# A change to a kernel

A Trainium2 kernel in raw Bass. Each change is traced through the code before it is run; then its result is given, and at the end why.

## The inputs

From the reference program:

~~~python
D_MODEL = 1024
BATCH = 1
SEQ = 512
DEPTH = 1
HG_WIDTH = D_MODEL // 2
HG_HEAD_DIM = 128
HG_HEADS = HG_WIDTH // HG_HEAD_DIM
ML_WIDTH = D_MODEL - HG_WIDTH
ML_V_DIM = 128
ML_HEADS = ML_WIDTH // ML_V_DIM
ML_QK_DIM = ML_V_DIM // 2
D_MIX = HG_WIDTH + ML_WIDTH
CONV_WIDTH = 4
D_FF = 2816
CHUNK = 64
EPS = 1e-6
SPLIT_SIZES = (HG_WIDTH, HG_WIDTH, HG_WIDTH, HG_WIDTH,
               ML_HEADS * ML_QK_DIM, ML_HEADS * ML_QK_DIM,
               ML_WIDTH, ML_WIDTH,
               ML_HEADS, ML_HEADS)
D_IN = 4 * HG_WIDTH + 2 * ML_HEADS * ML_QK_DIM + 2 * ML_WIDTH + 2 * ML_HEADS
DEPTH_2 = 2
MEM_LEN = 256
SGU_BLOCK = 128
A_GROUPS = 4
A_WIDTH = D_MODEL // 2
A_GROUP_DIM = A_WIDTH // A_GROUPS
POOL_WINDOWS = (2, 4, 8, 16)
B_WIDTH = D_MODEL // 2
B_GROUP_DIM = B_WIDTH // len(POOL_WINDOWS)
C_WIDTH = D_MODEL
CONV_K = 3
XATTN_HEADS = 4
XATTN_HEAD_DIM = D_MODEL // XATTN_HEADS
D_FF_2 = ((8 * D_MODEL // 3 + 127) // 128) * 128
FFN_CONV_K = 3
LN_EPS = 1e-5
def setup_inputs(seed=0):
    out = dict(first_inputs(seed))
    for name, value in second_inputs(seed + 1).items():
        if name != "x":
            out[name + "_2"] = value
    return out
def setup_inputs(seed=0):
    import zlib
    import numpy as np
    out = dict(_drawn_inputs(seed))
    spreads = {}
    factors = {'conv_b': 4.13,
     'sgu_ln_g_2': 6.784,
     'sgu_ln_b_2': 24.619,
     'sgu_b_2': 3.022,
     'ffn_conv_b_2': 8.0,
     'pool_scale_2': 3.492}
    for name, (base, spread) in spreads.items():
        noise = np.random.default_rng([zlib.crc32(name.encode()), seed]).standard_normal(out[name].shape)
        drawn = base * np.exp(spread * noise) if base else spread * noise
        out[name] = __import__('jax').numpy.asarray(drawn.astype(out[name].dtype))
    for name, factor in factors.items():
        out[name] = (out[name] * factor).astype(out[name].dtype)
    return out
~~~

## The kernel

This version passes the check below. Parts that the changes do not touch are left out, as marked.

~~~python
import concourse.bass as bass
from concourse import mybir
from contextlib import ExitStack
P = 128
T = 512
D = 1024
KD = D // P
FF = 2816
KF = FF // P
MEM = 256
NT = T // P
HEADS = 4
# ... lines 13 to 16 left out
SLOTS = 4
SEVEN0, SEVEN1 = 3, KF
SEVENS = [range(SEVEN0, SEVEN1)] * 4
# ... lines 20 to 36 left out
TURN0 = {n: NT * i for i, n in enumerate(["start"] + OUTS)}
RMS_FIRST = {n: NT * i for i, n in enumerate(["down0", "mixout", "down1"])}
RMS_SECOND = {n: NT * i for i, n in enumerate(["start", "down0", "mixout"])}
LN0 = {n: NT * i for i, n in enumerate(["about", "wo0", "down2", "cout", "wo1", "down3"])}
ROWS = ["down0", "mixout", "down1", "about", "wo0", "down2", "cout", "wo1", "down3"]
# ... lines 42 to 44 left out
for _name, _n in VECTORS:
    VCOL[_name] = _c
# ... lines 47 to 52 stand in the diff
    V, S, G = nc.vector, nc.scalar, nc.gpsimd
    ctx = ExitStack()
    with ctx:
        KB = 1024
        BASE = 1152
        X0 = 107 * KB
        slab = ctx.enter_context(nc.sbuf_tensor("slab", [P, 57040], f32))
        def at(name, shape, dt, off):
            return nc.alloc_sbuf_tensor_at(name, shape, dt, offset=BASE + int(off))
# ... lines 62 to 69 stand in the diff
        C0 = X0 + 112 * KB + 512
        ident = at("ident", [P, P], f32, C0)
        ones = at("ones", [P, P], f32, C0 + 512)
        vec = at("vec", [P, N_VEC], f32, C0 + 1024)
        C1 = C0 + 1024 + (N_VEC * 4 + 31) // 32 * 32
        small = at("small", [P, 8], f32, C1)
        eps6, eps5, one, primed, eps24 = (small[:, n:n + 1] for n in range(5))
        stat = at("stat", [P, NT, 8], f32, C1 + 32)
        bnl = at("bnl", [P, NT, 12], f32, C1 + 160)
        tri = at("tri", [P, 2, P], f32, C1 + 352)
        A0 = 0
        def arena(name, shape, dt, kb):
            return at(name, shape, dt, A0 + kb * KB)
        h32 = arena("h32", [P, KF, T], f32, 0)
        gate_t = [arena(f"gate_t{n}", [P, T], f32, kb) for n, kb in enumerate((44, 48))]
# ... lines 85 to 101 stand in the diff
        xn = arena("xn", [P, 2, D], f32, 8)
        junk = arena("junk", [P, D], f32, 16)
# ... lines 104 to 125 left out
        wg_hi = arena("wg_hi", [P, KD, P], f32r, 84)
        wg_lo = arena("wg_lo", [P, KD, P], f32r, 88)
# ... lines 128 to 149 left out
        PAD = 16
# ... lines 151 to 160 left out
        yc = arena("yc", [P, KD, T], f32, 8)
# ... lines 162 to 169 stand in the diff
        v_lo = arena("v_lo", [P, 2, D], f32r, 96.5)
        q_hi = arena("q_hi", [P, 4, T], f32r, 8.125)
        q_lo = arena("q_lo", [P, 4, T], f32r, 16.125)
        pe_at = arena("pe_at", [P, 2, NT, MEM], f32, 24.25)
# ... lines 174 to 182 left out
        w_loaded = [sem(f"w_loaded{s}") for s in range(SLOTS)]
        w_hi_done = sem("w_hi_done")
        w_split = sem("w_split")
        gemm_done = sem("gemm_done")
# ... lines 187 to 223 left out
        h_high = sem("h_high")
# ... lines 225 to 227 left out
        t_sum = sem("t_sum")
        t_high = sem("t_high")
        t_split = sem("t_split")
# ... lines 231 to 236 left out
        product_done = sem("product_done")
# ... lines 238 to 240 left out
        SIG = {n: sem(n) for n in """gate_rows_mm c_columns_mm mlstm_m_mm mlstm_scores_mm mlstm_num_mm mlstm_den cum_decay_mm
            rows_taken hgrn_taken hgate_in q_decayed mgate_raw
            keys_transposed rest_decay_mm state_add_mm level_scores_mm hgrn_out_mm attn_scores_mm probs_transposed
            attn_out_mm spatial_mm pool_mm mlstm_weight mlstm_square mlstm_rms gate_w_hi
            lb_sigmoid mconv_start mqk_ready f_row_log mlstm_v exp_neg_m
            mlstm_gate hgrn_input logf_ready cum_decay keys_fm rest_decay q_decay
# ... lines 247 to 291 left out
        UP_GEN = ("start", "mixout", "wo0", "wo1")
# ... lines 293 to 322 left out
        def stage(u):
            return slice(2 * (u % SLOTS), 2 * (u % SLOTS) + 2)
        def block_b(t, k, n):
            return t[:, 4 * k:4 * k + 4, n * 256:n * 256 + 256]
# ... lines 327 to 332 left out
            return t[:, :, :].rearrange("p h (n two c) -> p (h n) two c", two=2, c=hs)
# ... lines 334 to 342 stand in the diff
            return bank[:, b:b + 2, :].rearrange("p b (k c) -> p (b k) c", c=P)
        def turn_bank(name, t):
            return 4 + 2 * (t % 2) if name in ("about", "cout") else 2 * t
        block = ctx.enter_context(nc.Block())
        @block.sync
        def _(sp):
            def stream(phase, first=0, last=None):
                for u in range(first, UNITS[phase] if last is None else last):
                    g = U0[phase] + u
                    if g >= SLOTS:
                        sp.wait_ge(*unit_used(g - SLOTS))
                    sp.dma_start(raw[:, g % SLOTS, :], a["w_full"][g]).then_inc(w_loaded[g % SLOTS], 16)
            def gain_rows(stage, n=2):
                sp.dma_start(rows_ab[:, 0:n, :], a["rows"][ROWS.index(stage), :, 0:n, :]).then_inc(rows_in, 16)
# ... lines 357 to 369 left out
            sp.wait_ge(gemm_done, gemm_at("up0", SEVEN1 - 1))
# ... lines 371 to 383 left out
            sp.wait_ge(gemm_done, gemm_at("up1", SEVEN1 - 1))
# ... lines 385 to 402 left out
            sp.wait_ge(gemm_done, gemm_at("up2", SEVEN1 - 1))
# ... lines 404 to 406 left out
            sp.dma_start(mem_raw[:, :, :], a["mem"]).then_inc(mem_in, 16)
            stream("cin", 4, 8)
            sp.wait_ge(a_lo_tok, TURN0["down2"] + NT)
# ... lines 410 to 413 left out
            sp.wait_ge(a_lo_tok, TURN0["cout"] + NT)
# ... lines 415 to 419 left out
            sp.wait_ge(gemm_done, gemm_at("up3", SEVEN1 - 1))
# ... lines 421 to 431 left out
        def _(gp):
            def low_odd(gen, src, hi=a_hi, lo=a_lo):
                for k in (5, 7, 1, 3) if gen == "about" else (1, 3, 5, 7):
                    gp.wait_ge(a_hi_k, hi_at(gen, k))
                    G.tensor_tensor(lo[:, k, :], src(k), hi[:, k, :], ALU.subtract).then_inc(a_odd, 1)
            def rest_weight_sums(f, u):
                j, w = NTH_SEVEN[f, u], raw[:, (U0[f"up{f}"] + u) % SLOTS, :]
                s2, s4 = s23_raw[:, j % 2, 0:QS], s4_raw[:, j % 2, :]
                gp.wait_ge(first_sum, j + 1)
                at = list(SEVENS[f]).index(u)
                if at >= 2:
                    gp.wait_ge(gemm_done, gemm_at(f"up{f}", SEVENS[f][at - 2], 0))
                G.tensor_tensor(s2, w[:, 2 * QS:3 * QS], w[:, 0:QS], ALU.subtract).then_inc(second_sum, 1)
                gp.wait_ge(second_sum, j + 1)
                G.tensor_tensor(s4, w[:, QS:2 * QS], s2, ALU.subtract).then_inc(rest_sums, 1)
# ... lines 447 to 453 stand in the diff
                    rest_weight_sums(f, u)
            up(0)
            for l, hs in enumerate(LEVELS):
# ... lines 457 to 467 left out
                G.tensor_tensor(d[:, :, 0, :], mid, g[:, :, 0, :], ALU.subtract).then_inc(SIG["level_diff"], 1)
            gp.wait_ge(SIG["q_decay"], 1)
            gp.wait_ge(SIG["hgrn_input"], 6)
            G.tensor_tensor(q_dec[:, :, :], q_dec[:, :, :], q_fm[:, :, :], ALU.mult).then_inc(SIG["q_decayed"], 1)
            low_odd("mixout", lambda k: hgate[:, k, :] if k < HEADS else mgate[:, k - HEADS, :], m_hi, m_lo)
            up(1)
            low_odd("about", lambda k: ug[:, k, :] if k < 4 else pool[1][:, k - 4, PAD:PAD + T])
            low_odd("wo0", lambda k: o32[:, k % 2, :], o_hi, o_lo)
            up(2)
            low_odd("cout", lambda k: yc[:, k, :], y_hi, y_lo)
            low_odd("wo1", lambda k: o32[:, k % 2, :], o_hi, o_lo)
            up(3)
# ... lines 480 to 493 stand in the diff
                        last = mm(bank[:, b + m, cols], w[:, s, c0:c0 + P], act_in[:, k, cols],
                                  start=(k == 0 and j == 0), stop=(k == KD - 1 and j == 2))
                return last
            def feature_units(name, first, last):
                for u in range(first, last):
                    pe.wait_ge(w_split, U0[name] + u + 1)
                    bank_wait(name, u)
                    for m in range(2):
                        feature_tile(name, u, m, slice(0, T)).then_inc(gemm_done, 1)
            def product(b, weights, c0, moving, first):
                (w, low), (m_high, m_low) = weights, moving
                for k in range(KD // 2):
                    for i, (st, mv) in enumerate(((w, m_high), (low, m_high), (w, m_low))):
# ... lines 507 to 522 stand in the diff
                w = w_hi[:, s, :], w_lo[:, s, :]
                s23 = s23_hi[:, j % 2, :], s23_lo[:, j % 2, :]
                s4 = s4_hi[:, j % 2, :], s4_lo[:, j % 2, :]
                run_starts = first_of_run(f, u)
                pe.wait_ge(w_split, U0[name] + u + 1)
# ... lines 528 to 554 stand in the diff
                    if is_seven(f, u):
                        seven_unit(f, u)
# ... lines 557 to 559 left out
                    for m in range(2):
                        feature_tile(name, u, m, slice(0, T), up_bank(f, u)).then_inc(gemm_done, 1)
            def head_units(name, gen):
                early, late = slice(0, T // 2), slice(T // 2, T)
                pe.wait_ge(a_lo_tok, TURN0[gen] + 2)
# ... lines 565 to 575 left out
                turn(gen, 3)
                feature_tile(name, 1, 1, early)
                pe.wait_ge(a_lo_tok, TURN0[gen] + NT)
                for u in range(2):
                    for m in range(2):
                        feature_tile(name, u, m, late).then_inc(gemm_done, 1)
            def token_tile(name, u, t):
# ... lines 583 to 589 stand in the diff
            def token_units(name, first, last):
                for u in range(first, last):
                    pe.wait_ge(w_split, U0[name] + u + 1)
                    bank_wait(name, u)
                    for m in range(2):
                        token_tile(name, u, 2 * m)
                        token_tile(name, u, 2 * m + 1).then_inc(gemm_done, 1)
            def turn(gen, t):
                src = x if gen not in RMS_SECOND else xn
                row = t if gen not in RMS_SECOND else t % 2
                b = turn_bank(gen, t)
                pe.wait_ge(x_tok, TURN0[gen] + t + 1)
                if gen in ("about", "cout"):
                    pe.wait_ge(y_taken, Y0[gen] + NT)
                    if t >= 2:
                        pe.wait_ge(a_lo_tok, TURN0[gen] + t - 1)
# ... lines 606 to 608 left out
            def rows_part(name, u, t, acts, k_of, first, last):
                s = (U0[name] + u) % SLOTS
                hi, lo = acts
                for r in range(2):
                    k = k_of(u) + r
                    for n in range(2):
                        c0 = r * D + n * T
                        for j, (w, act_in) in enumerate(((w_hi, hi), (w_lo, hi), (w_hi, lo))):
                            done = mm(bank[:, 2 * t + n, :], act_in[:, k, tok(t)], w[:, s, c0:c0 + T],
                                      start=(first and r == 0 and j == 0), stop=(last and r == 1 and j == 2))
                return done
# ... lines 620 to 626 stand in the diff
                    for t in (0, 1, 3, 2):
                        if u == 0 and t == 0:
# ... lines 629 to 646 left out
                    part(n - 1, t).then_inc(y_done, 1)
                if name == "down3":
# ... lines 649 to 654 stand in the diff
                        for r in range(2):
                            for j, (w, act_in) in enumerate(((w_hi, h_hi), (w_lo, h_hi), (w_hi, h_lo))):
                                c0 = r * D + half * T
                                last = mm(bank[:, 2 * t + half, :], act_in[:, 2 * (u % SLOTS) + r, tok(t)], w[:, s, c0:c0 + T],
                                          start=False, stop=(u == n - 1 and r == 1 and j == 2))
                    last.then_inc(half_done if half == 0 else y_done, 1)
            def mix_out(name):
# ... lines 662 to 669 stand in the diff
                    pe.wait_ge(a_hi_k, hi_at(name, k + 1))
                    pe.wait_ge(*low_at(name, k))
                    pe.wait_ge(*low_at(name, k + 1))
                order = (2, 3, 0, 1) if name == "cout" else (0, 1, 2, 3)
                for n, half in enumerate((order[:2], order[2:])):
                    for u in range(2):
                        if n == 0:
                            ready(u)
                        for t in half:
                            if u == 0 and t == half[0]:
                                if name == "cout" and n == 1:
                                    pe.wait_ge(*freed("cin", 11))
                                elif name == "about":
                                    pe.wait_ge(*(freed("ab", 5) if n == 0 else (SIG["ab_ya"], 4)))
# ... lines 684 to 696 left out
            def piece(u, m):
                if m == 0:
                    pe.wait_ge(w_split, U0["mixin"] + u + 1)
                    bank_wait("mixin", u)
                if u in (2, 3, 8, 9):
                    token_tile("mixin", u, 2 * m)
                    token_tile("mixin", u, 2 * m + 1).then_inc(gemm_done, 1)
                else:
                    feature_tile("mixin", u, m, slice(0, T)).then_inc(gemm_done, 1)
            def mlstm_rows():
# ... lines 707 to 713 stand in the diff
            def mlstm_columns():
                pe.wait_ge(SIG["exp_neg_m"], 1)
                pe.wait_ge(SIG["c_row"], 1)
                pe.wait_ge(*freed("mixin", 9))
# ... lines 718 to 821 left out
            def mixer():
# ... lines 823 to 825 left out
                    token_tile("mixin", u, 0)
                    if u:
                        turn("down0", 3)
                    token_tile("mixin", u, 1)
# ... lines 830 to 834 left out
                        last = token_tile("mixin", u, t)
# ... lines 836 to 895 left out
                pe.wait_ge(*freed("mixin", 12))
                pe.wait_ge(*freed("mixin", 13))
# ... lines 898 to 922 left out
                part(3, 3).then_inc(y_done, 1)
# ... lines 924 to 929 stand in the diff
                pe.wait_ge(w_split, U0[phase] + u + 1)
                bank_wait(phase, u)
                for m in range(2):
                    for k in range(KD):
                        for j, (w, src) in enumerate(((w_hi, mem_hi), (w_hi, mem_lo), (w_lo, mem_hi))):
# ... lines 935 to 941 left out
                    last.then_inc(gemm_done, 1)
            def attention(layer):
                qn, wn = f"q{layer}", f"wo{layer}"
                a0 = 4 * layer
                def queries(u, m):
# ... lines 947 to 952 left out
                    feature_tile(qn, u, m, slice(0, T), 0).then_inc(gemm_done, 1)
# ... lines 954 to 1086 left out
        def _(act):
# ... lines 1088 to 1093 left out
            def split_upto(g):
                for u in range(split_to[0], min(g + 1, N_UNITS)):
                    act.wait_ge(w_loaded[u % SLOTS], 16 * (u // SLOTS + 1))
                    if unit_of(u) is not None:
                        act.wait_ge(first_sum, unit_of(u) + 1)
                    S.activation(w_hi[:, u % SLOTS, :], raw[:, u % SLOTS, :], ACT.Copy).then_inc(w_hi_done, 1)
# ... lines 1100 to 1120 left out
            def take_turned(gen, t):
                act.wait_ge(turned, TURN0[gen] + t + 1)
                S.activation(high_of(gen)[:, :, tok(t)], pair(turn_bank(gen, t)), ACT.Copy).then_inc(a_hi_tok, 1)
            def high_sums(f, u):
# ... lines 1125 to 1128 left out
                S.activation(s4_hi[:, j % 2, :], s4_raw[:, j % 2, :], ACT.Copy).then_inc(s_high, 1)
            def copy_a11b11(f, u):
                act.wait_ge(*hidden_at(f, u - 2))
                act.wait_ge(*product_at(f, u, "A11 B11"))
                S.activation(gate_t[u % 2][:, 0:256], bank[:, up_bank(f, u), 0:256], ACT.Copy).then_inc(copied, 1)
            def copy_s1t1(f, u):
                act.wait_ge(*product_at(f, u, "S1 T1"))
                S.activation(h32[:, u, 256:512], bank[:, up_bank(f, u) + 1, 0:256], ACT.Copy).then_inc(copied, 1)
            def copy_u(f, u):
                act.wait_ge(*product_at(f, u, "S2 T2"))
                S.activation(gate_t[u % 2][:, 256:512], bank[:, up_bank(f, u), 0:256], ACT.Copy).then_inc(copied, 1)
# ... lines 1140 to 1146 stand in the diff
                vc = VCOL["ffn_conv_w_2"] + 3 * KF * (f - 2)
                vb = VCOL["ffn_conv_b_2"] + KF * (f - 2)
                for n in range(KF):
# ... lines 1150 to 1157 left out
                    else:
                        act.wait_ge(gemm_done, gemm_at(name, n, 0))
# ... lines 1160 to 1177 left out
                    if n < 2:
# ... lines 1179 to 1185 stand in the diff
                        hidden_high(f, n - KF + 2)
# ... lines 1187 to 1299 left out
            def hgrn_input(u):
                act.wait_ge(gemm_done, gemm_at("mixin", u))
                if u < 2:
                    ins = S.activation(sigm[:, u, :, :], tokens(u), ACT.Sigmoid)
                elif u < 4:
                    ins = S.activation(v_tm[:, :, (u - 2) * 256:(u - 1) * 256], tokens(u), ACT.Copy)
                else:
                    ins = S.activation(q_fm[:, 2 * u - 8:2 * u - 6, :], bank[:, 2 * (u % 2):2 * (u % 2) + 2, :], ACT.Silu)
# ... lines 1308 to 1457 left out
            ab = U0["ab"]
            split_upto(ab + 3)
            for u in (0, 1):
                act.wait_ge(gemm_done, gemm_at("ab", u))
                S.activation(pool[0][:, 2 * u:2 * u + 2, PAD:PAD + T], bank[:, 2 * u:2 * u + 2, :],
                             ACT.Copy).then_inc(SIG["pool_in"], 1)
            for u in (2, 3):
                split_upto(ab + u + 2)
                b = 2 * (u % 2)
                act.wait_ge(gemm_done, gemm_at("ab", u))
# ... lines 1468 to 1470 left out
            act.wait_ge(SIG["sgu_stats"], 4)
# ... lines 1472 to 1478 stand in the diff
                S.activation(ug[:, 2 * (u - 4):2 * (u - 4) + 2, :], bank[:, 2 * (u % 2):2 * (u % 2) + 2, :],
                             ACT.Gelu_apprx_tanh).then_inc(SIG["sgu_u"], 1)
            for k in (4, 5, 6, 7, 0, 1, 2, 3):
                act.wait_ge(*((SIG["ab_ya"], k + 1) if k < 4 else (SIG["ab_yb"], k - 3)))
                src = ug[:, k, :] if k < 4 else pool[1][:, k - 4, PAD:PAD + T]
                S.activation(a_hi[:, k, :], src, ACT.Copy).then_inc(a_hi_k, 1)
            for layer in range(2):
                if layer == 1:
                    ci, cw = U0["cin"], VCOL["c_conv_w_2"]
                    for u in range(12):
                        split_upto(ci + u + 2)
                        if 1 <= u <= 8:
                            act.wait_ge(SIG["c_product"], u)
                            S.activation(yc[:, u - 1, :], ch[:, (u - 1) % 2, :], ACT.Copy,
                                         scale=vec[:, cw + 15 + u:cw + 16 + u]).then_inc(SIG["c_conv_start"], 1)
                        if u < 8:
                            b = 2 * (u % 2)
                            act.wait_ge(gemm_done, gemm_at("cin", u, 0))
                            if u >= 2:
                                act.wait_ge(SIG["c_product"], u - 2 + 1)
# ... lines 1499 to 1505 stand in the diff
                                S.activation(y_hi[:, k, :], yc[:, k, :], ACT.Copy).then_inc(a_hi_k, 1)
                end = ("about", "cout")[layer]
                kv = U0[f"kv{layer}"]
                def mem_out(u):
                    act.wait_ge(gemm_done, gemm_at(f"kv{layer}", u))
                    S.activation(kv_part(u, k_hi, v_hi), bank[:, 2 * (u % 2):2 * (u % 2) + 2, 0:MEM], ACT.Copy).then_inc(SIG["mem_kv"], 1)
# ... lines 1512 to 1520 left out
                q0 = U0[f"q{layer}"]
                w0 = U0[f"wo{layer}"]
                def queries_out(u, m):
                    act.wait_ge(gemm_done, gemm_at(f"q{layer}", u, m))
                    if u >= 2:
                        act.wait_ge(SIG["attn_scores_mm"], 4 * layer + u - 1)
                    S.activation(q_hi[:, 2 * (u % 2) + m, :], bank[:, m, :], ACT.Copy).then_inc(SIG["attn_q"], 1)
# ... lines 1528 to 1537 left out
                def transposed(g):
                    act.wait_ge(SIG["probs_transposed"], 4 * layer + g + 1)
                    S.activation(p_hi[:, g % 2, :, :], bank[:, 6:8, :], ACT.Copy).then_inc(SIG["probs_t"], 1)
                def out_high(g):
                    act.wait_ge(SIG["attn_o32"], 4 * layer + g + 1)
                    for d in range(2):
                        S.activation(o_hi[:, 2 * g + d, :], o32[:, d, :], ACT.Copy).then_inc(a_hi_k, 1)
# ... lines 1545 to 1574 left out
        def _(dve):
# ... lines 1576 to 1625 left out
            def last_ln(name):
                t = NT - 1
                halves = slice(0, T), slice(T, D)
                for n, cols in enumerate(halves):
                    dve.wait_ge(*((y_done, Y0[name] + NT) if n else (half_done, 1)))
                    link(V.scalar_tensor_tensor(x[:, t, cols], x[:, t, cols], ALPHA, bank[:, 2 * t + n, :], ALU.mult, ALU.add))
                    ins = V.bn_stats(bnl[:, t, 6 * n:6 * n + 6], x[:, t, cols])
# ... lines 1633 to 1635 left out
                for cols in halves:
                    ins = V.scalar_tensor_tensor(ln_u[:, t % 2, cols], x[:, t, cols], stat[:, t, 0:1], rows_ab[:, 0, cols],
# ... lines 1638 to 1644 left out
            def low_turned(gen, t):
                dve.wait_ge(a_hi_tok, TURN0[gen] + t + 1)
                V.tensor_tensor(low_of(gen)[:, :, tok(t)], pair(turn_bank(gen, t)), high_of(gen)[:, :, tok(t)],
                                ALU.subtract).then_inc(a_lo_tok, 1)
            def token_sums(f, which):
                def late(k):
                    return bank[:, 4 + k:8:2, :].rearrange("p t (k c) -> p t k c", c=P)
# ... lines 1652 to 1659 stand in the diff
                elif which == 2:
                    dve.wait_ge(t_sum, 3 * f + 1)
                    V.tensor_tensor(t2, late(1), t1, ALU.subtract).then_inc(t2_sum, 1)
                else:
                    dve.wait_ge(t2_sum, f + 1)
                    V.tensor_tensor(t4, b(1, 0)[0], t2, ALU.subtract).then_inc(t_step, 1)
            def first_weight_sum(f, u):
                g = U0[f"up{f}"] + u
                w = raw[:, g % SLOTS, :]
                dve.wait_ge(w_loaded[g % SLOTS], 16 * (g // SLOTS + 1))
                V.tensor_tensor(w[:, 2 * QS:3 * QS], w[:, 2 * QS:3 * QS], w[:, 3 * QS:4 * QS],
                                ALU.add).then_inc(first_sum, 1)
            def third_weight_sum(f, u):
                j, w = NTH_SEVEN[f, u], raw[:, (U0[f"up{f}"] + u) % SLOTS, :]
                dve.wait_ge(second_sum, j + 1)
                V.tensor_tensor(s23_raw[:, j % 2, QS:2 * QS], w[:, 3 * QS:4 * QS], s23_raw[:, j % 2, 0:QS],
                                ALU.subtract).then_inc(third_sum, 1)
            def low_sums(f, u):
                j = NTH_SEVEN[f, u]
                dve.wait_ge(s_high, j + 1)
                V.tensor_tensor(s23_lo[:, j % 2, :], s23_raw[:, j % 2, :], s23_hi[:, j % 2, :], ALU.subtract)
                V.tensor_tensor(s4_lo[:, j % 2, :], s4_raw[:, j % 2, :], s4_hi[:, j % 2, :],
                                ALU.subtract).then_inc(s_split, 1)
            def low_tokens(f, ks):
                for k in ks:
                    dve.wait_ge(t2_sum, f + 1)
                    if k == 1:
                        dve.wait_ge(t_step, 3 * f + 3)
# ... lines 1688 to 1697 stand in the diff
                dve.wait_ge(*copied_at(f, u, "A11 B11"))
# ... lines 1699 to 1705 left out
            def c22(f, u):
                late, b = h32[:, u, 256:512], up_bank(f, u)
                dve.wait_ge(*copied_at(f, u, "S1 T1"))
                dve.wait_ge(gemm_done, gemm_at(f"up{f}", u, 0))
                V.tensor_tensor(late, late, bank[:, b, 0:256], ALU.add).then_inc(results, 1)
            def up(f):
# ... lines 1712 to 1714 left out
                dve.wait_ge(a_lo_tok, TURN0[UP_GEN[f]] + NT)
# ... lines 1716 to 1912 left out
            for u in range(2):
                dve.wait_ge(SIG["hgrn_input"], u + 1)
                cols = slice(u * 256, (u + 1) * 256)
                s4 = sigm[:, u, :, :]
# ... lines 1917 to 1930 left out
            def conv_taps(t):
                dve.wait_ge(SIG["mconv_start"], t + 1)
                for tap in (1, 2, 3):
                    ins = V.scalar_tensor_tensor(mqk[:, t, tap:T], bank[:, t, 0:T - tap],
# ... lines 1935 to 1946 left out
            def take_scores(l):
# ... lines 1948 to 1950 left out
                if l == 0:
                    ins = V.copy_predicated(scores[:, :, :].rearrange("p h (n c) -> p (h n) c", c=P),
                                            masks[:, l:l + 1, :].broadcast_to([P, HEADS * NT, P]),
                                            bank[:, 4:8, :].rearrange("p h (n c) -> p (h n) c", c=P))
                else:
                    hs = LEVELS[l - 1]
                    later = masks[:, l, :].rearrange("p (b two c) -> p b two c", two=2, c=hs)[:, :, 1, :]
                    ins = V.copy_predicated(
# ... lines 1959 to 1965 left out
            for n in (1, 2):
                for h in range(HEADS):
                    ins = V.scalar_tensor_tensor(states[:, n, h, :], states[:, n - 1, h, :],
# ... lines 1969 to 2011 left out
            for n in range(NT):
                dve.wait_ge(SIG["hgrn_square"], n + 1)
                ins = V.tensor_reduce(hcol[:, n, :], squares[:, n, :].rearrange("p (h v) -> p h v", h=HEADS), AX.X, ALU.add)
# ... lines 2015 to 2078 left out
            ab = U0["ab"]
            split_upto(ab + 3)
            for n in range(3):
                ins = V.memset(pool[n][:, :, 0:PAD], 0.0)
# ... lines 2083 to 2086 left out
            for g in range(4):
# ... lines 2088 to 2096 left out
                V.scalar_tensor_tensor(pool[2][:, g, rest], src[:, g, rest], 1.0 / (2 << g), pool[0][:, g, rest],
                                       ALU.mult, ALU.subtract).then_inc(SIG["pooled"], 1)
# ... lines 2099 to 2107 left out
            for t in range(NT):
                ins = V.tensor_scalar(gv[:, t, :], gv[:, t, :], mv4[:, t, 0:1], rs4[:, t:t + 1], ALU.subtract, ALU.mult)
            link(ins)
            link(V.tensor_tensor(gv[:, :, :], gv[:, :, :], ab_rows[:, 0:1, :].broadcast_to([P, NT, T]), ALU.mult))
            V.memset(ws_t[64:128, :, 0:64], 0.0)
            V.tensor_tensor(gv[:, :, :], gv[:, :, :], ab_rows[:, 1:2, :].broadcast_to([P, NT, T]),
# ... lines 2114 to 2120 stand in the diff
                c0 = VCOL["pool_scale_2"] + g
                V.tensor_scalar(pool[1][:, g, PAD:PAD + T], bank[:, 4 + g, :], vec[:, c0:c0 + 1], None,
                                ALU.mult).then_inc(SIG["ab_yb"], 1)
            low_parts("about", lambda k: pool[1][:, k - 4, PAD:PAD + T], (4, 6))
# ... lines 2125 to 2132 left out
            for layer in range(2):
                if layer == 1:
                    ci, cw = U0["cin"], VCOL["c_conv_w_2"]
                    for u in range(12):
                        split_upto(ci + u + 2)
                        b = 2 * (u % 2)
                        if u < 8:
                            dve.wait_ge(SIG["c_gate"], u + 1)
                            dve.wait_ge(gemm_done, gemm_at("cin", u))
# ... lines 2142 to 2149 left out
                        else:
                            j = 2 * (u - 8)
                            dve.wait_ge(gemm_done, gemm_at("cin", u))
                            V.tensor_tensor(yc[:, j:j + 2, :], yc[:, j:j + 2, :], bank[:, b:b + 2, :],
                                            ALU.mult).then_inc(SIG["c_y"], 1)
# ... lines 2155 to 2161 stand in the diff
                split_upto(kv + 1)
# ... lines 2163 to 2166 left out
                for u in range(8):
                    split_upto(kv + u + 2)
                    dve.wait_ge(SIG["mem_kv"], 8 * layer + u + 1)
                    V.tensor_tensor(kv_part(u, k_lo, v_lo), bank[:, 2 * (u % 2):2 * (u % 2) + 2, 0:MEM],
                                    kv_part(u, k_hi, v_hi), ALU.subtract).then_inc(SIG["mem_low"], 1)
                    if u < NT:
                        low_turned(end, u)
                q0 = U0[f"q{layer}"]
# ... lines 2175 to 2197 left out
                def query_low(u, m):
                    dve.wait_ge(SIG["attn_q"], 8 * layer + 2 * u + m + 1)
                    c = 2 * (u % 2) + m
                    V.tensor_tensor(q_lo[:, c, :], bank[:, m, :], q_hi[:, c, :], ALU.subtract).then_inc(SIG["q_low"], 1)
                def probs_low(g):
                    dve.wait_ge(SIG["probs_t"], 4 * layer + g + 1)
                    V.tensor_tensor(p_lo[:, g % 2, :, :], bank[:, 6:8, :], p_hi[:, g % 2, :, :],
                                    ALU.subtract).then_inc(SIG["probs_low"], 1)
# ... lines 2206 to 2244 left out
def kernel(**inputs):
# ... lines 2246 to 2248 left out
    def tiles(w, order):
        n = w.shape[1] // P
        w = w.reshape(KD, P, n, P).transpose(2, 1, 0, 3)[np.asarray(order)]
        return w.reshape(len(order) // 2, 2, P, KD * P).transpose(0, 2, 1, 3).reshape(-1, P, FULL)
# ... lines 2253 to 2262 left out
    mix, ab, cin = i["w_mix_in"][0], i["ab_w_in_2"][0], i["c_w_in_2"][0]
# ... lines 2264 to 2271 left out
    for layer in range(2):
# ... lines 2273 to 2289 left out
    for layer in range(2):
# ... lines 2291 to 2320 left out
~~~

## The check

Each version is built for the chip and then run in the instruction-level simulator with its race detector on. The run must end, and the outputs must be finite and agree with the reference within bounds. A version can fail by a data race, a semaphore race, a deadlock, NaN or inf, wrong values, a read of memory that it has not written, or a refusal by the build. The simulator fills memory that was never written with NaN and refuses most reads of bytes that still belong to an earlier tile.

## Change 1, to the kernel above

~~~diff
--- before.py
+++ after.py
@@ -47,6 +47,12 @@
     _c += _n
 N_VEC = _c
 GEN = {n: KD * i for i, n in enumerate(["mixout", "about", "wo0", "cout", "wo1"])}
+ACTS_AT = {"start": 64, "down0": 256, "mixout": 128, "down1": 192, "about": 384, "wo0": 256, "down2": 256, "cout": 64, "wo1": 320}
+T_AT = (64, 128, 256, 320)
+H_AT = (64, 128, 192, 320)
+MEM_AT = (256, 384)
+ACTS_OF = {"up0": "start", "mixin": "down0", "up1": "mixout", "ab": "down1", "q0": "about", "up2": "wo0", "cin": "down2",
+           "q1": "cout", "up3": "wo1"}
 def build(nc, a):
     f32, f32r, u32 = mybir.dt.float32, mybir.dt.float32r, mybir.dt.uint32
     ACT, ALU, AX = mybir.ActivationFunctionType, mybir.AluOpType, mybir.AxisListType
@@ -62,8 +68,8 @@
         x = at("x", [P, NT, D], f32, X0)
         a_hi = at("a_hi", [P, KD, T], f32r, X0 + 16 * KB)
         a_lo = at("a_lo", [P, KD, T], f32r, X0 + 32 * KB)
-        u_hi = at("u_hi", [P, KD, T], f32r, X0 + 16 * KB + 192)
-        u_lo = at("u_lo", [P, KD, T], f32r, X0 + 32 * KB + 192)
+        acts = {gen: tuple(at(f"{part}_{gen}", [P, KD, T], f32r, X0 + (16 + 16 * n) * KB + off) for n, part in enumerate(("hi", "lo")))
+                for gen, off in ACTS_AT.items()}
         raw = at("raw", [P, SLOTS, FULL], f32, X0 + 48 * KB + 512)
         w_lo = at("w_lo", [P, SLOTS, FULL], f32r, X0 + 48 * KB + 512)
         w_hi = at("w_hi", [P, SLOTS, FULL], f32r, X0 + 80 * KB + 512)
@@ -85,17 +91,17 @@
         gate_f = arena("gate_f", [P, T], f32, 46)
         QT = KD // 2 * (T // 2)
         QS = KD // 2 * P
-        t_hi = arena("t_hi", [P, 4, KD // 2, T // 2], f32r, 50.1875)
-        t_raw = arena("t_raw", [P, 4, KD // 2, T // 2], f32, 66.1875)
-        t_lo = arena("t_lo", [P, 4, KD // 2, T // 2], f32r, 66.1875)
+        t_his = [arena(f"t_hi{f}", [P, 4, KD // 2, T // 2], f32r, 50 + T_AT[f] / KB) for f in range(4)]
+        t_raws = [arena(f"t_raw{f}", [P, 4, KD // 2, T // 2], f32, 66 + T_AT[f] / KB) for f in range(4)]
+        t_los = [arena(f"t_lo{f}", [P, 4, KD // 2, T // 2], f32r, 66 + T_AT[f] / KB) for f in range(4)]
         s23_raw = arena("s23_raw", [P, 2, 2 * QS], f32, 82.5)
         s23_lo = arena("s23_lo", [P, 2, 2 * QS], f32r, 82.5)
         s23_hi = arena("s23_hi", [P, 2, 2 * QS], f32r, 90.5)
         s4_raw = arena("s4_raw", [P, 2, QS], f32, 98.5)
         s4_lo = arena("s4_lo", [P, 2, QS], f32r, 98.5)
         s4_hi = arena("s4_hi", [P, 2, QS], f32r, 102.5)
-        h_hi = arena("h_hi", [P, 2 * SLOTS, T], f32r, 50.5)
-        h_lo = arena("h_lo", [P, 2 * SLOTS, T], f32r, 66.5)
+        h_his = [arena(f"h_hi{f}", [P, 2 * SLOTS, T], f32r, 50.5 - H_AT[f] / KB) for f in range(4)]
+        h_los = [arena(f"h_lo{f}", [P, 2 * SLOTS, T], f32r, 66.5 - H_AT[f] / KB) for f in range(4)]
         rows_ab = arena("rows_ab", [P, 2, D], f32, 88.3125)
         ln_u = arena("ln_u", [P, 2, D], f32, 96.3125)
         res = arena("res", [P, 2, D], f32, 0)
@@ -162,8 +168,8 @@
         y_hi = arena("y_hi", [P, KD, T], f32r, 24)
         y_lo = arena("y_lo", [P, KD, T], f32r, 40)
         mem_raw = arena("mem_raw", [P, KD, MEM], f32, 56)
-        mem_hi = arena("mem_hi", [P, KD, MEM], f32r, 64.3125)
-        mem_lo = arena("mem_lo", [P, KD, MEM], f32r, 72.3125)
+        mem_his = [arena(f"mem_hi{n}", [P, KD, MEM], f32r, 64 + MEM_AT[n] / KB) for n in range(2)]
+        mem_los = [arena(f"mem_lo{n}", [P, KD, MEM], f32r, 72 + MEM_AT[n] / KB) for n in range(2)]
         k_hi = arena("k_hi", [P, KD, MEM], f32r, 80.3125)
         k_lo = arena("k_lo", [P, KD, MEM], f32r, 55.8125)
         v_hi = arena("v_hi", [P, 2, D], f32r, 0)
@@ -334,9 +340,9 @@
         def kv_part(u, k, v):
             return k[:, 2 * u:2 * u + 2, :] if u < 4 else v[:, :, (u - 4) * 256:(u - 3) * 256]
         def high_of(gen):
-            return u_hi if gen in UP_GEN else a_hi
+            return acts[gen][0]
         def low_of(gen):
-            return u_lo if gen in UP_GEN else a_lo
+            return acts[gen][1]
         def tok(t):
             return slice(t * P, (t + 1) * P)
         def pair(b):
@@ -447,7 +453,7 @@
             def token_sums(f):
                 for i, (n, low, op) in enumerate(((0, (0, 0), ALU.subtract), (2, (0, 1), ALU.subtract), (3, (1, 0), ALU.add))):
                     gp.wait_ge(t_step, 3 * f + i + 1)
-                    G.tensor_tensor(t_raw[:, n, :, :], t_raw[:, n, :, :], block_b(u_lo, *low), op).then_inc(t_sum, 1)
+                    G.tensor_tensor(t_raws[f][:, n, :, :], t_raws[f][:, n, :, :], block_b(low_of(UP_GEN[f]), *low), op).then_inc(t_sum, 1)
             def up(f):
                 token_sums(f)
                 for u in SEVENS[f]:
@@ -480,14 +486,16 @@
         @block.tensor
         def _(pe):
             mm = nc.tensor.matmul
-            PARTS = ((w_hi, a_hi), (w_lo, a_hi), (w_hi, a_lo))
+            def parts_of(name):
+                hi, lo = acts[ACTS_OF[name]]
+                return (w_hi, hi), (w_lo, hi), (w_hi, lo)
             def bank_wait(name, u):
                 if u >= 2:
                     pe.wait_ge(*freed(name, u - 2))
             def feature_tile(name, u, m, cols, b=None):
                 s = (U0[name] + u) % SLOTS
                 b = 2 * (u % 2) if b is None else b
-                parts = ((w_hi, u_hi), (w_lo, u_hi), (w_hi, u_lo)) if name.startswith("up") else PARTS
+                parts = parts_of(name)
                 for k in range(KD):
                     for j, (w, act_in) in enumerate(parts):
                         c0 = (m * KD + k) * P
@@ -507,16 +515,17 @@
                         done = mm(bank[:, b, 0:256], st[:, c0 + k * P:c0 + k * P + P], mv[:, k, :],
                                   start=(first and k == 0 and i == 0), stop=(k == KD // 2 - 1 and i == 2), skip_group_check=True)
                 return done
-            def b_block(k, n):
-                return block_b(u_hi, k, n), block_b(u_lo, k, n)
-            def t_block(n):
-                return t_hi[:, n - 1, :, :], t_lo[:, n - 1, :, :]
+            def b_block(f, k, n):
+                hi, lo = acts[UP_GEN[f]]
+                return block_b(hi, k, n), block_b(lo, k, n)
+            def t_block(f, n):
+                return t_his[f][:, n - 1, :, :], t_los[f][:, n - 1, :, :]
             def fourth_product(f, u):
                 s, b = (U0[f"up{f}"] + u) % SLOTS, up_bank(f, u)
                 if u == SEVEN0:
                     pe.wait_ge(t_split, 4 * f + 4)
                 pe.wait_ge(*c22_at(f, u))
-                product(b, (w_hi[:, s, :], w_lo[:, s, :]), 3 * QS, t_block(4), False).then_inc(gemm_done, 1)
+                product(b, (w_hi[:, s, :], w_lo[:, s, :]), 3 * QS, t_block(f, 4), False).then_inc(gemm_done, 1)
             def seven_unit(f, u):
                 name = f"up{f}"
                 j, s, b = NTH_SEVEN[f, u], (U0[name] + u) % SLOTS, up_bank(f, u)
@@ -528,27 +537,27 @@
                 bank_wait(name, u)
                 if u == SEVEN0:
                     pe.wait_ge(t2_sum, f + 1)
-                product(b, w, 0, b_block(0, 0), True).then_inc(product_done, 1)
+                product(b, w, 0, b_block(f, 0, 0), True).then_inc(product_done, 1)
                 if u == SEVEN0:
                     pe.wait_ge(t_split, 4 * f + 1)
-                product(b + 1, w, 2 * QS, t_block(1), True).then_inc(product_done, 1)
+                product(b + 1, w, 2 * QS, t_block(f, 1), True).then_inc(product_done, 1)
                 if run_starts:
-                    product(b + 2, w, QS, b_block(1, 0), True).then_inc(product_done, 1)
+                    product(b + 2, w, QS, b_block(f, 1, 0), True).then_inc(product_done, 1)
                 else:
                     fourth_product(f, u - 1)
                 pe.wait_ge(s_split, j + 1)
                 if u == SEVEN0:
                     pe.wait_ge(t_split, 4 * f + 2)
                 pe.wait_ge(*copied_at(f, u, "A11 B11"))
-                product(b, s23, 0, t_block(2), False).then_inc(product_done, 1)
+                product(b, s23, 0, t_block(f, 2), False).then_inc(product_done, 1)
                 pe.wait_ge(*copied_at(f, u, "S1 T1"))
-                product(b + 1, s4, 0, b_block(1, 1), False).then_inc(product_done, 1)
+                product(b + 1, s4, 0, b_block(f, 1, 1), False).then_inc(product_done, 1)
                 if not run_starts:
-                    product(b + 2, w, QS, b_block(1, 0), True).then_inc(product_done, 1)
+                    product(b + 2, w, QS, b_block(f, 1, 0), True).then_inc(product_done, 1)
                 if u == SEVEN0:
                     pe.wait_ge(t_split, 4 * f + 3)
                 pe.wait_ge(*copied_at(f, u, "U"))
-                product(b, s23, QS, t_block(3), False).then_inc(gemm_done, 1)
+                product(b, s23, QS, t_block(f, 3), False).then_inc(gemm_done, 1)
             def up_units(f):
                 name = f"up{f}"
                 for u in range(2, KF):
@@ -583,7 +592,7 @@
                 s, b = (U0[name] + u) % SLOTS, 2 * (u % 2) + t // 2
                 c0 = (t % 2) * 256
                 for k in range(KD):
-                    for j, (w, act_in) in enumerate(PARTS):
+                    for j, (w, act_in) in enumerate(parts_of(name)):
                         last = mm(bank[:, b, c0:c0 + 256], act_in[:, k, tok(t)], w[:, s, k * 256:k * 256 + 256],
                                   start=(k == 0 and j == 0), stop=(k == KD - 1 and j == 2))
                 return last
@@ -620,7 +629,7 @@
             def down(name, f):
                 n = UNITS[name]
                 def part(u, t):
-                    return rows_part(name, u, t, (h_hi, h_lo), lambda u: 2 * (u % SLOTS), u == 0, u == n - 1)
+                    return rows_part(name, u, t, (h_his[f], h_los[f]), lambda u: 2 * (u % SLOTS), u == 0, u == n - 1)
                 for u in range(n - 3):
                     pe.wait_ge(w_split, U0[name] + u + 1)
                     pe.wait_ge(h_split, n * f + u + 1)
@@ -649,6 +658,7 @@
                     last_tile(name)
             def last_tile(name):
                 n, t = UNITS[name], NT - 1
+                h_hi, h_lo = h_his[3], h_los[3]
                 for half in range(2):
                     for u in range(n - 3, n):
                         s = (U0[name] + u) % SLOTS
@@ -662,8 +672,8 @@
                 def k_of(u):
                     return (2 * u + HEADS) % KD if name == "about" else 2 * u
                 def part(u, t):
-                    acts = (y_hi, y_lo) if name == "cout" else (a_hi, a_lo)
-                    return rows_part(name, u, t, acts, k_of, u == 0, u == 3)
+                    ins = (y_hi, y_lo) if name == "cout" else (a_hi, a_lo)
+                    return rows_part(name, u, t, ins, k_of, u == 0, u == 3)
                 def ready(u):
                     pe.wait_ge(w_split, U0[name] + u + 1)
                     k = k_of(u)
@@ -707,7 +717,7 @@
                 pe.wait_ge(SIG["gate_w_lo"], 1)
                 pe.wait_ge(*freed("mixin", 6))
                 for k in range(KD):
-                    for j, (w, act_in) in enumerate(((wg_hi, a_hi), (wg_hi, a_lo), (wg_lo, a_hi))):
+                    for j, (w, act_in) in enumerate(((wg_hi, high_of("down0")), (wg_hi, low_of("down0")), (wg_lo, high_of("down0")))):
                         last = mm(bank[:, 0, :], w[:, k, :], act_in[:, k, :],
                                   start=(k == 0 and j == 0), stop=(k == KD - 1 and j == 2))
                 last.then_inc(SIG["gate_rows_mm"], 1)
@@ -924,6 +934,7 @@
             def memory_unit(phase, u):
                 s, b = (U0[phase] + u) % SLOTS, 2 * (u % 2)
                 layer = int(phase[-1])
+                mem_hi, mem_lo = mem_his[layer], mem_los[layer]
                 if u == 0:
                     pe.wait_ge(SIG["mem_lo_done"], layer + 1)
                     pe.wait_ge(y_taken, Y0[("about", "cout")[layer]] + 2)
@@ -1140,7 +1151,7 @@
             def hidden_high(f, u):
                 act.wait_ge(*hidden_at(f, 2 * u + 1))
                 act.wait_ge(*stage_free(f, u))
-                S.activation(h_hi[:, stage(u), :], h32[:, 2 * u:2 * u + 2, :], ACT.Copy).then_inc(h_high, 1)
+                S.activation(h_his[f][:, stage(u), :], h32[:, 2 * u:2 * u + 2, :], ACT.Copy).then_inc(h_high, 1)
             def up(f):
                 conv = f >= 2
                 name = f"up{f}"
@@ -1179,7 +1190,7 @@
                         for i in (2 * n, 2 * n + 1):
                             k = (0, 2, 1, 3)[i]
                             act.wait_ge(*((t2_sum, f + 1) if k == 1 else (t_sum, 3 * f + (1, None, 2, 3)[k])))
-                            S.activation(t_hi[:, k, :, :], t_raw[:, k, :, :], ACT.Copy).then_inc(t_high, 1)
+                            S.activation(t_his[f][:, k, :, :], t_raws[f][:, k, :, :], ACT.Copy).then_inc(t_high, 1)
                     if is_seven(f, n + 1):
                         copy_u(f, n + 1)
                     if n >= KF - 2:
@@ -1472,7 +1483,7 @@
             S.activation(rs4[:, :], mv4[:, :, 1], ACT.Sqrt, bias=eps5).then_inc(SIG["sgu_std"], 1)
             split_upto(ab + 6)
             act.wait_ge(mem_in, 16)
-            S.activation(mem_hi[:, :, :], mem_raw[:, :, :], ACT.Copy).then_inc(SIG["mem_hi_done"], 1)
+            S.activation(mem_his[0][:, :, :], mem_raw[:, :, :], ACT.Copy).then_inc(SIG["mem_hi_done"], 1)
             for u in (4, 5):
                 split_upto(ab + u + 2)
                 act.wait_ge(gemm_done, gemm_at("ab", u))
@@ -1499,7 +1510,7 @@
                             S.activation(cc[:, u % 2, :], bank[:, b, :], ACT.Copy).then_inc(SIG["c_gate"], 1)
                         if u == 9:
                             act.wait_ge(mem_in, 32)
-                            S.activation(mem_hi[:, :, :], mem_raw[:, :, :], ACT.Copy).then_inc(SIG["mem_hi_done"], 1)
+                            S.activation(mem_his[1][:, :, :], mem_raw[:, :, :], ACT.Copy).then_inc(SIG["mem_hi_done"], 1)
                         if u >= 8:
                             act.wait_ge(SIG["c_y"], u - 7)
                             for k in (2 * u - 16, 2 * u - 15):
@@ -1652,8 +1663,8 @@
                 def tiles(t):
                     return t.rearrange("p k (t c) -> p t k c", c=P)
                 def b(k, n):
-                    return tiles(block_b(u_hi, k, n)), tiles(block_b(u_lo, k, n))
-                t1, t2, t3, t4 = (tiles(t_raw[:, n, :, :]) for n in range(4))
+                    return tuple(tiles(block_b(part, k, n)) for part in acts[UP_GEN[f]])
+                t1, t2, t3, t4 = (tiles(t_raws[f][:, n, :, :]) for n in range(4))
                 if which == 1 or which == 3:
                     dst, k, high = (t1, 0, b(0, 0)[0]) if which == 1 else (t3, 1, b(0, 1)[0])
                     V.tensor_tensor(dst, late(k), high, ALU.subtract).then_inc(t_step, 1)
@@ -1688,10 +1699,10 @@
                     else:
                         dve.wait_ge(t_sum, 3 * f + (1, None, 2, 3)[k])
                     dve.wait_ge(t_high, 4 * f + (1, 3, 2, 4)[k])
-                    V.tensor_tensor(t_lo[:, k, :, :], t_raw[:, k, :, :], t_hi[:, k, :, :], ALU.subtract).then_inc(t_split, 1)
+                    V.tensor_tensor(t_los[f][:, k, :, :], t_raws[f][:, k, :, :], t_his[f][:, k, :, :], ALU.subtract).then_inc(t_split, 1)
             def hidden_low(f, u):
                 dve.wait_ge(h_high, UNITS["down0"] * f + u + 1)
-                V.tensor_tensor(h_lo[:, stage(u), :], h32[:, 2 * u:2 * u + 2, :], h_hi[:, stage(u), :],
+                V.tensor_tensor(h_los[f][:, stage(u), :], h32[:, 2 * u:2 * u + 2, :], h_his[f][:, stage(u), :],
                                 ALU.subtract).then_inc(h_split, 1)
             def c11(f, u):
                 early, b = gate_t[u % 2][:, 0:256], up_bank(f, u)
@@ -2114,7 +2125,7 @@
                             ALU.add).then_inc(SIG["sgu_v_ready"], 1)
             split_upto(ab + 6)
             dve.wait_ge(SIG["mem_hi_done"], 1)
-            V.tensor_tensor(mem_lo[:, :, :], mem_raw[:, :, :], mem_hi[:, :, :], ALU.subtract).then_inc(SIG["mem_lo_done"], 1)
+            V.tensor_tensor(mem_los[0][:, :, :], mem_raw[:, :, :], mem_his[0][:, :, :], ALU.subtract).then_inc(SIG["mem_lo_done"], 1)
             split_upto(ab + 7)
             for g in range(4):
                 dve.wait_ge(SIG["pool_mm"], g + 1)
@@ -2155,7 +2166,7 @@
                             low_parts("cout", lambda k: yc[:, k, :], (j,), y_hi, y_lo)
                         if u == 10:
                             dve.wait_ge(SIG["mem_hi_done"], 2)
-                            V.tensor_tensor(mem_lo[:, :, :], mem_raw[:, :, :], mem_hi[:, :, :],
+                            V.tensor_tensor(mem_los[1][:, :, :], mem_raw[:, :, :], mem_his[1][:, :, :],
                                             ALU.subtract).then_inc(SIG["mem_lo_done"], 1)
                 end = ("about", "cout")[layer]
                 kv = U0[f"kv{layer}"]
~~~

### Trace

1. Hunks in the diff's order.
 - Offset tables are added: ACTS_AT (64 to 384 bytes), T_AT, H_AT, MEM_AT = (256, 384), ACTS_OF.
 - `u_hi`/`u_lo` (offset 192) give way to `acts[gen]`, one pair of views per generation. `a_hi`/`a_lo` stay at offset 0.
 - `t_hi`, `t_raw`, `t_lo`, `h_hi`, `h_lo` become four views each, indexed by f.
 - `mem_hi`/`mem_lo` become two views each, at 64 KB and 72 KB plus MEM_AT[n].
 - `high_of`/`low_of` return `acts`. GpSimd `token_sums` uses `t_raws[f]` and `low_of(UP_GEN[f])`.
 - Tensor engine: `parts_of(name)`, `b_block(f, ..)`, `t_block(f, n)`, `h_his[f]`, `ins` in place of `acts` in `mix_out`, gate rows from "down0", and `mem_his[layer]` in `memory_unit`.
 - Scalar and Vector engines: the same renames for hidden, token and memory splits.
 - No semaphore, wait, bank or count changes.

2. Names. Does each read use the name that was written? ACTS_OF maps up0 to start, mixin to down0, up1 to mixout, ab to down1, q0 to about, up2 to wo0, cin to down2, q1 to cout, up3 to wo1. UP_GEN = ("start", "mixout", "wo0", "wo1") agrees for f = 0..3. `take_turned` and `low_turned` write `high_of(gen)` and `low_of(gen)`. `feature_tile` and `token_tile` read `parts_of(name)`. The mLSTM gate rows read "down0", as mixin does. In `mix_out`, the local name `ins` avoids hiding the outer `acts`. `last_tile` uses `h_his[3]`, and it is called for "down3". The names close.

3. Space for `acts`. [P, 8, 512] f32r is 16 KB per partition. The low view starts at X0 + 32 KB + off and ends at X0 + 48 KB + off. The largest off is 384, and `raw` starts at X0 + 48 KB + 512. The high view ends at X0 + 32 KB + off, exactly where its own low view starts. `x` ends at X0 + 16 KB. No neighbour is touched.

4. Between generations, can the first `about` tokens land on bytes still read as `a_hi`? `turn` has `pe.wait_ge(y_taken, Y0[gen] + NT)` for about and cout, so the rows made from `a_hi`/`a_lo` have been finished and taken before the transpose that `take_turned` waits for. The views at 384 can then be written. The wo0 turns follow attention work that depends on the q0 products on the same PE queue; the Trainium skill's TensorE page states that MATMULs complete in program order. That closes those two transitions.

5. Token views. `t_hi` is 4*4*256*4 = 16384 bytes. For f = 0..3 it spans 50 KB + (64, 128, 256, 320) to 66 KB + the same. `gate_t[1]` ends at 48 + 2 = 50 KB. `t_los[3]` ends at 82 KB + 320, and `s23_raw` begins at 82 KB + 512. Both outer edges hold.

6. Hidden views. `h_hi` starts at 50 KB + (448, 384, 320, 192) and `h_lo` at 66 KB + (448, 384, 320, 192), each 16 KB long. The last `h_lo` end is 82 KB + 448, below 82 KB + 512.
 Does a low hidden view now meet `t_hi`? For f = 0, 1, 2, `t_hi` ends at 66 KB + 64, 128, 256 and `h_lo` starts at 66 KB + 448, 384, 320: disjoint. For f = 3, `t_his[3]` ends at 66 KB + 320 and `h_los[3]` starts at 66 KB + 192: 128 shared bytes, which are the tail of T4 and the head of stage 0.
 T4 is read last by `fourth_product(3, 21)`. `hidden_low(3, 0)` waits only `h_high`, and `hidden_high(3, 0)` waits `hidden_at(3, 1)` and `stage_free(3, 0)`. The definition of `stage_free` is left out, so this overlap stays open. If it waits for the last up product, the overlap is harmless.

7. Memory views. [P, 8, 256] f32r is 8 * 256 * 4 = 8192 bytes per partition.
 - `mem_raw`: 56 KB to 64 KB.
 - `mem_his[0]`: 64 KB + 256 to 72 KB + 256. `mem_los[0]`: 72 KB + 256 to 80 KB + 256.
 - `mem_his[1]`: 64 KB + 384 to 72 KB + 384. `mem_los[1]`: 72 KB + 384 to 80 KB + 384.
 - `k_hi = arena("k_hi", [P, KD, MEM], f32r, 80.3125)`: starts at 80 KB + 320.
 The old `mem_lo` at 72.3125 ended exactly at 80.3125, where `k_hi` starts. The layer 0 view ends 64 bytes below it. The layer 1 view runs 64 bytes past it. The shared bytes are `mem_los[1][:, 7, 240:256]` and `k_hi[:, 0, 0:16]`.

8. Are both alive together in layer 1? The Vector engine writes `mem_los[1]` at u == 10 of cin and raises `mem_lo_done`. `memory_unit("kv1", u)` sets `mem_hi, mem_lo = mem_his[layer], mem_los[layer]`. It loops `for k in range(KD)` over `(w_hi, mem_lo)` among its parts, for every unit, so k = 7 is read each time. The matmul line itself is left out, but the key units evacuate `bank[:, ..., 0:MEM]`, so all 256 memory columns, 240 to 255 among them, have to be read.
 The writer is `mem_out(0)`: `act.wait_ge(gemm_done, gemm_at(f"kv{layer}", u))`, then an activation into `kv_part(u, k_hi, v_hi)`. For u = 0 that is `k[:, 0:2, :]`, which includes `k_hi[:, 0, 0:16]`.

9. Does anything order unit 1's reads against that write? Trip by trip:
 - Unit 0: PE finishes both halves and raises `gemm_done`.
 - ScalarE is released by unit 0's count and writes `k_hi[:, 0:2, :]`.
 - Unit 1: PE waits `w_split` >= U0["kv1"] + 2 and `bank_wait`, which does nothing for u < 2. It then reads `mem_lo[:, 7, :]`.
 `mem_out(0)` names unit 0's completion, not unit 1's, and unit 1's printed waits name no `mem_kv` count. The weight split could delay unit 1, but it cannot make the ScalarE write wait for unit 1's read. The accesses are unordered in at least one direction.

10. A middle trip and the last. Unit 2 has to wait for its bank to be freed by unit 0's evacuation, so it reads after `k_hi[0]` is written. It then takes 16 key values per partition in place of the small remainders of the memory, and units 3 to 7 do the same. Those products are wrong for memory rows 240 to 255. So even a schedule that misses the collision in unit 1 feeds wrong keys and values into layer 1. In the other direction, no `mem_los[1]` write follows to spoil `k_hi`.

11. Layer 0 again: `mem_los[0]` ends at 80 KB + 256, 64 bytes clear, so kv0 runs correctly and the fault waits for kv1. `mem_his[1]` ends at 72 KB + 384, exactly at its low view. `k_lo` (55.8125 to 63.8125 KB) overlaps `mem_raw` as before and meets neither new split view.

12. Weighing. The strongest fault is the 64-byte overlap of `mem_los[1]` with `k_hi`: a ScalarE write released by kv1 unit 0 against PE reads in unit 1. With a race detector on, this should be reported as a data race before any output is compared. A refused read, or wrong values on a chip, would be the fallback. The 128-byte overlap in the f = 3 feed-forward comes later and depends on an unprinted wait.

Verdict before the run: it fails with a data race (chance of passing: 4 in 100).

### Result

The version failed with a data race.

~~~text
RaceCondition: Single-core race (core 0)
WRITE(k_hi_183) without proper synchronization with prior op READ(mem_lo1_182) which is PE instruction #11402, but this WRITE is only synchronized with PE instructions through #11371.
Prior Instruction I-13304 :  PE Matmult out=[dt.float32@bank_set+1024:[[4096, 128], [1, 256]]] in=[dt.float32r@mem_lo1_182_set+1792:[[2048, 128], [1, 256]], dt.float32r@w_hi_72_set+896:[[8192, 128], [1, 128]]] start_tensor_calc=False stop_tensor_calc=False tile_size=(128, 128) tile_position=(0, 0) 
Current Instruction I-18753 : ACT Activation wait:S[gemm_done]>=222 out=[dt.float32r@k_hi_183_set:[[2048, 128], [1, 512]]] in=[dt.float32@bank_set:[[4096, 128], [512, 2], [1, 256]], 0, 1, 0] func=ActivationFunctionType.Copy  update:S[mem_kv]++1
  Fi
~~~

## Trying a fix

Steps 7 to 9: PE #11402 reads `mem_lo1_182` from element 1792, row 7, while I-18753 writes `k_hi_183`, ordered only through #11371 by `gemm_done>=222`. `MEM_AT` needs at most 320. The message is cut at "Fi". Step 6's f = 3 overlap needs mending too.

~~~diff
--- before.py
+++ after.py
@@ -50,6 +50,6 @@
 ACTS_AT = {"start": 64, "down0": 256, "mixout": 128, "down1": 192, "about": 384, "wo0": 256, "down2": 256, "cout": 64, "wo1": 320}
 T_AT = (64, 128, 256, 320)
-H_AT = (64, 128, 192, 320)
-MEM_AT = (256, 384)
+H_AT = (64, 128, 192, 0)
+MEM_AT = (256, 320)
 ACTS_OF = {"up0": "start", "mixin": "down0", "up1": "mixout", "ab": "down1", "q0": "about", "up2": "wo0", "cin": "down2",
            "q1": "cout", "up3": "wo1"}
~~~

`mem_los[1]` now ends at 80 KB + 320, where `k_hi` starts, and still differs from layer 0. `h_los[3]` starts at 66 KB + 512, past the end of `t_his[3]` at 66 KB + 320, and ends where `s23_raw` starts. Both placements are those of the passing kernel, and no count changes. The risk left is a later collision in q1, wo1 or up3 through the shifted `acts` or token views, whose left-out neighbours cannot be checked. Chance of passing: 86 in 100.

The patched version passed the check.

The run confirms the patch, though not on a chip. The patch cures the fault by placement: `mem_los[1]` ends where `k_hi` starts. It adds no wait and gives up only the offsets `MEM_AT[1]` = 384 and `H_AT[3]` = 320. "Step 6's f = 3 overlap needs mending too" says more than is shown: the shared bytes are real, but whether they race rests on the left-out `stage_free`. No run tested the `MEM_AT` edit alone, so that need is not proven.

## Why change 1 failed

A write must be ordered after every earlier read of the bytes it replaces, here by the writer's wait; the checker's message shows this rule. Before the change, `mem_lo` ended exactly at `k_hi`: the placement protected it, not a semaphore.

A chip would be harmed: by the Trainium skill's overview page, unsynced engine accesses to one memory are a real hazard, and later kv1 units likely read `mem_lo` at k = 7 after keys have replaced those bytes.

The trace in hindsight. Steps 7 to 9 decided it. The [1, 256] operand in I-13304 also settles step 8's inference about the left-out matmul line.

Step 3 says too much in "No neighbour is touched", which holds for `x` and `raw` only: the `about` high view ends at X0 + 32 KB + 384, while `a_lo` starts at X0 + 32 KB, so 384 bytes are shared in space.

Step 4 rested on left-out lines for attention and covered only some generations. It is also wrong for `cout`: `mix_out` makes those rows from `y_hi`/`y_lo`, not from `a_hi`/`a_lo`. Step 10 relied on `freed`, whose definition is not printed.

Step 6's f = 3 overlap, 320 - 192 = 128 bytes, recounts correctly. No run settles whether it would race. The patched version lacks it: `h_los[3]` starts at 66 KB + 512, 192 bytes past the end of `t_his[3]`.

To carry over. When one buffer is split into per-layer views with different byte offsets, compute both ends of each view against its neighbours, and for any overlap check that the later write is ordered after every earlier access to the shared bytes, up to the last unit that reads them.
